# A change to a kernel

A Trainium2 kernel in raw Bass. Each change is traced through the code before it is run; then its result is given, and at the end why.

## The inputs

From the reference program:

~~~python
D_MODEL = 2048
BATCH = 1
SEQ = 512
DEPTH = 1
A_HEADS = 8
A_HEAD_DIM = 64
A_WIDTH = A_HEADS * 2 * A_HEAD_DIM
B_HEADS = 8
B_HEAD_DIM = 128
B_WIDTH = B_HEADS * B_HEAD_DIM
B_GROUPS = ((128, 1), (512, 4), (2048, 16))
C_WIDTH = 1024
C_CONV = 3
N_BRANCH = 3
Q_BLOCK = 128
N_ALIBI = A_HEADS + len(B_GROUPS) * B_HEADS
RMS_EPS = 1e-6
SPLIT_SIZES = ([A_WIDTH] * 4
               + [B_WIDTH] * (3 * len(B_GROUPS))
               + [B_WIDTH]
               + [C_WIDTH] * 4
               + [N_BRANCH * D_MODEL])
N_IN = int(sum(SPLIT_SIZES))
SPLIT_POINTS = [int(v) for v in np.cumsum(SPLIT_SIZES)[:-1]]
kernel_name = "hybrid_diffattn_dilated_shortconv_gated_merge"
_drawn_inputs = setup_inputs
def setup_inputs(seed: int = 0) -> dict:
    key = jax.random.key(seed)
    ks = jax.random.split(key, 16)
    f32 = jnp.float32
    nrm = lambda k, shape, s: (jax.random.normal(k, shape, f32) * s).astype(f32)
    return {
        "x": nrm(ks[0], (BATCH, SEQ, D_MODEL), 1.0),
        "norm_g": 1.0 + nrm(ks[1], (DEPTH, D_MODEL), 0.02),
        "w_in": nrm(ks[2], (DEPTH, D_MODEL, N_IN), D_MODEL ** -0.5),
        "gate_b": nrm(ks[3], (DEPTH, N_BRANCH * D_MODEL), 0.02),
        "lambda_q1": nrm(ks[4], (DEPTH, A_HEAD_DIM), 0.1),
        "lambda_k1": nrm(ks[5], (DEPTH, A_HEAD_DIM), 0.1),
        "lambda_q2": nrm(ks[6], (DEPTH, A_HEAD_DIM), 0.1),
        "lambda_k2": nrm(ks[7], (DEPTH, A_HEAD_DIM), 0.1),
        "subln_g": 1.0 + nrm(ks[8], (DEPTH, 2 * A_HEAD_DIM), 0.02),
        "conv_w": nrm(ks[9], (DEPTH, C_CONV, C_WIDTH), C_CONV ** -0.5),
        "w_branch_a": nrm(ks[10], (DEPTH, A_WIDTH, D_MODEL), A_WIDTH ** -0.5),
        "w_branch_b": nrm(ks[11], (DEPTH, B_WIDTH, D_MODEL), B_WIDTH ** -0.5),
        "w_branch_c": nrm(ks[12], (DEPTH, C_WIDTH, D_MODEL), C_WIDTH ** -0.5),
        "w_out": nrm(ks[13], (DEPTH, D_MODEL, D_MODEL), D_MODEL ** -0.5),
        "final_g": 1.0 + nrm(ks[14], (D_MODEL,), 0.02),
    }
def setup_inputs(seed=0):
    import zlib
    import numpy as np
    out = dict(_drawn_inputs(seed))
    spreads = {}
    factors = {'norm_g': 3.526,
     'gate_b': 8.0,
     'lambda_q1': 2.884,
     'lambda_k1': 7.938,
     'lambda_q2': 8.0,
     'lambda_k2': 3.275,
     'subln_g': 8.0,
     'final_g': 2.784}
    for name, (base, spread) in spreads.items():
        noise = np.random.default_rng([zlib.crc32(name.encode()), seed]).standard_normal(out[name].shape)
        drawn = base * np.exp(spread * noise) if base else spread * noise
        out[name] = __import__('jax').numpy.asarray(drawn.astype(out[name].dtype))
    for name, factor in factors.items():
        out[name] = (out[name] * factor).astype(out[name].dtype)
    return out
~~~

## The kernel

This version passes the check below. Parts that the changes do not touch are left out, as marked.

~~~python
import math
from contextlib import ExitStack
import concourse.bass as bass
from concourse import mybir
P = 128
D = 2048
T = 512
KT = D // P
HEADS = 8
HU = 8 * P
RING = 3
NBLK1, NHU1 = 18, 36
W1 = HEADS * NHU1
# ... lines 14 to 19 left out
C_MA, C_M0, C_M12, C_ID, C_ONE, C_SL = 0, 512, 512 + 515, 1283, 1283 + 128, 1283 + 256
C_END = C_SL + 4 * HEADS
S_G, S_SUB, S_CONV = 0, 16, 17
S_END = 41
TO_LINE, TO_LINE_1 = 24, 8
AQ, AK, AV, AZ, Q0, K0, Q1, K1, Q2, K2, V0, V1, V2, BZ, CB, CC, CX, CZ = range(NBLK1)
PRODUCTS, STEPS = 7, 28
QUADS_G, QUADS_O = 6, 2
GROUPS, NU = 12, 4
# ... lines 29 to 35 stand in the diff
CHAIN = [ON_X, ON_Z, ON_X, ON_Y, ON_X, ON_Z, ON_X]
FRESH = [True, True, False, True, False, False, False]
GIVES = [(0, 1, True), (3, -1, True), (1, 1, True), (0, 1, False), (3, -1, False), (1, 1, False), (2, -1, True)]
LAST_OF = {0: 3, 3: 4, 1: 5, 2: 6}
EVICT_AT = {6: 0, 10: 1, 14: 2, 18: 3, 22: 4, 26: 5}
TANH_AT = {20: 0, 24: 3}
S_ORDER = [2, 3, 0, 1]
# ... lines 43 to 50 stand in the diff
STAGED = SPLIT + [AV, V0, V1, V2]
TURN_P, TURN_V = [5, 8, 11, 14], [7, 10, 13]
TURN_SPLIT = [0, 1, 2, 3, 4, 5, 7, 8, 11, 14]
SPLIT_AT = (0, 8, 10)
FIRST_UNITS = [(0, 0), (1, 0), (0, 1), (1, 1)]
X_LOADS = [(0, 1), (1, 1)] + [(k, 2) for k in range(2, KT, 2)]
WARM = 22
SQ_ROUNDS = [range(0, 6), range(6, 11), range(11, KT)]
X_ADDS = KT - 1
def program(nc, wst, wg, wb, wo, x_t, x_tok, cols_d, rows_d, lam_d, const_d, out_d):
    f32, f32r = mybir.dt.float32, mybir.dt.float32r
    ALU, ACT, AX = mybir.AluOpType, mybir.ActivationFunctionType, mybir.AxisListType
    y_dram = nc.dram_tensor("y_dram", (3 * HEADS, P, T), f32, kind="Internal").ap()
    g_dram = nc.dram_tensor("g_dram", (3, 4, P, D), f32, kind="Internal").ap()
    s_dram = nc.dram_tensor("s_dram", (HEADS, 4, P, HU), f32, kind="Internal").ap()
    with ExitStack() as ctx:
        def sb_in(c):
            return lambda name, shape, dt=f32: c.enter_context(nc.sbuf_tensor(name, shape, dt))
        def sem(name):
            return ctx.enter_context(nc.semaphore(name))
# ... lines 71 to 80 left out
        raw = [sb(f"raw{i}", [P, HU]) for i in range(RING)]
        w_hi = [sb(f"w_hi{i}", [P, HU], f32r) for i in range(RING)]
        w_lo = [sb(f"w_lo{i}", [P, HU], f32r) for i in range(RING)]
        with ExitStack() as c1:
            s1 = sb_in(c1)
            act_hi, act_lo = s1("act_hi", [P, KT, T], f32r), s1("act_lo", [P, KT, T], f32r)
            ssum = s1("ssum", [P, 4, HU])
# ... lines 88 to 115 left out
            slopes = s1("slopes", [P, 4 * HEADS])
# ... lines 117 to 129 left out
        with ExitStack() as c2:
# ... lines 131 to 134 left out
            kb = s2("kb", [P, 12 * 1024])
            gin = s2("gin", [P, 8, C])
            s2("pad4", [P, 16])
            rows = s2("rows", [P, D])
        with ExitStack() as c3:
            s3 = sb_in(c3)
            s3("below3", [P, 2 * KT * T])
            tb_f = s3("tb_f", [P, 12 * 1024])
            kb_r = s3("kb_r", [P, 12 * 1024], f32r)
# ... lines 144 to 150 stand in the diff
        t3 = b12
        f1, f2, f4 = [part(tb_f, n) for n in (1, 2, 5)]
        f3 = act_lo_f[:, 0:8, H:T]
        operands_g = [b11, t1, t2, b21, t3, b22, t4]
        y_parts = [[tile[:, 4096 * n:4096 * (n + 1)].rearrange("p (k q) -> p k q", k=8) for n in at]
                   for tile, at in ((tb, (0, 1)), (kb_r, (1, 2)))] + [[act_hi[:, 0:8, :], act_hi[:, 8:16, :]]]
        y_raw = kb[:, 0:4096].rearrange("p (k q) -> p k q", k=8)
        merged = act_lo_f[:, :, :].rearrange("p (s k) q -> p s (k q)", s=4)
        m_t = tb_f[:, 0:8192].rearrange("p (k q) -> p k q", k=KT)
        flat_hi = act_hi[:, :, :].rearrange("p k q -> p (k q)")
        flat_gin = gin[:, :, :].rearrange("p k q -> p (k q)")
        o11 = [part(tb, 4), part(tb, 5)]
        o_t1, o_t2, o_t4 = [[part(kb_r, n), part(kb_r, n + 1)] for n in (0, 2, 4)]
        o_t3 = [part(gin_r, n) for n in (0, 1)]
        o21, o22 = [[part(flat_hi, n), part(flat_hi, n + 1)] for n in (0, 2)]
        operands_o = [o11, o_t1, o_t2, o21, o_t3, o22, o_t4]
        g1f, g4f, g3f = part(kb, 3), part(kb, 5), part(flat_gin, 1)
        m11, m12 = [m_t[:, 0:8, h * H:(h + 1) * H] for h in range(2)]
        m21, m22 = [m_t[:, 8:16, h * H:(h + 1) * H] for h in range(2)]
        res = merged
        pb = [ctx.enter_context(nc.psum_tensor(f"proj{i}", [P, T], f32)) for i in range(RING)]
        sc_ps = [ctx.enter_context(nc.psum_tensor(f"sc_ps{i}", [P, T], f32)) for i in range(2)]
        tr_ps = [ctx.enter_context(nc.psum_tensor(f"tr_ps{i}", [P, T], f32)) for i in range(2)]
        o_ps = ctx.enter_context(nc.psum_tensor("o_ps", [P, T], f32))
        pairs = [sc_ps, tr_ps, [o_ps, pb[0]], [pb[1], pb[2]]]
        sets = [sc_ps + tr_ps, [o_ps] + pb]
        cols_in, lam_ones_in, const_in = sem("cols_in"), sem("lam_ones_in"), sem("const_in")
# ... lines 178 to 185 stand in the diff
        y_stored = [sem(f"y_stored{b}") for b in range(3)]
        g_stored = [sem(f"g_stored{b}") for b in range(8)]
        out_stored = sem("out_stored")
        hi_done, lo_done, pe_used = sem("hi_done"), sem("lo_done"), sem("pe_used")
        evac_done = sem("evac_done")
        xh_done, xl_done = sem("xh_done"), sem("xl_done")
        xsq_done, xacc_add, ss_done, std_done = sem("xsq_done"), sem("xacc_add"), sem("ss_done"), sem("std_done")
        warm_set = sem("warm_set")
        rcol_done, rrow_done = sem("rcol_done"), sem("rrow_done")
        sq_split = sem("sq_split")
        qh_done, ql_done, t_hi = sem("qh_done"), sem("ql_done"), sem("t_hi")
        m15_hi, m15_lo = sem("m15_hi"), sem("m15_lo")
        lam_sum, lam_exp, lam_set, lam_bc = sem("lam_sum"), sem("lam_exp"), sem("lam_set"), sem("lam_bc")
        s_ready, s_free = sem("s_ready"), sem("s_free")
        t_ready, t_free = sem("t_ready"), sem("t_free")
# ... lines 201 to 207 stand in the diff
        o_got, sq_done, g_done = sem("o_got"), sem("sq_done"), sem("g_done")
        fsum_done, froot_done, fcol_done = sem("fsum_done"), sem("froot_done"), sem("fcol_done")
        fin_v, fin_s = sem("fin_v"), sem("fin_s")
        dve_step = sem("dve_step")
        block = ctx.enter_context(nc.Block())
        def natural(ap):
            return ap
        def by_class(ap):
            return ap.rearrange("p (b c) -> p c b", c=4)
        def as_class(ap):
            return ap.rearrange("p (c b) -> p c b", c=4)
        @block.sync
        def _(sp):
            def load_w(slot, n):
                src = wst[n, :, :] if isinstance(n, int) else wst[bass.ds(n, 1), :, :].rearrange("o p f -> p (o f)")
                sp.dma_start(raw[slot][:, :], src).then_inc(raw_in[slot], 16)
            sp.dma_start(cols[:, :], cols_d).then_inc(cols_in, 16)
            for g, (k, n) in enumerate(X_LOADS):
                if k in SPLIT_AT:
                    load_w(SPLIT_AT.index(k), SPLIT_AT.index(k))
                sp.dma_start(x_raw[:, k:k + n, :], x_t[k:k + n, :, :].rearrange("k p t -> p k t")).then_inc(x_in[g], 16)
            sp.dma_start(masks[:, :], const_d[:, 0:C_ID]).then_inc(const_in, 16)
            sp.dma_start(ident[:, :], const_d[:, C_ID:C_ID + P]).then_inc(const_in, 16)
            sp.dma_start(slopes[:, :], const_d[:, C_SL:C_END]).then_inc(const_in, 16)
            with sp.Fori(1, W1 // RING) as i:
                for s in range(RING):
                    sp.wait_ge(lo_done, RING * i + s - RING + 1)
                    load_w(s, RING * i + s)
            def load_ring(x, src):
                sp.dma_start(raw[x % RING][:, :], src).then_inc(raw_in[x % RING], 16)
            def ring_free(x):
# ... lines 239 to 259 stand in the diff
                b, cg = divmod(g, 4)
                sp.dma_start(gin[:, 4 * (g % 2):4 * (g % 2) + 4, :],
                             g_dram[b, :, :, C * cg:C * (cg + 1)].rearrange("s p q -> p s q")).then_inc(gin_in[g % 2], 16)
# ... lines 263 to 292 stand in the diff
                for u in range(NU):
                    ring_free(X_B + NU * g + u)
                    load_ring(X_B + NU * g + u, wb[g, u, :, :])
                    if g < 2 and u == 3:
                        for n in range(4 * g, 4 * g + 4):
                            sp.wait_ge(g_stored[n], 16 * QUADS_G)
                        load_gates(g)
                    if g >= 2 and u == 2:
                        if g < 6:
                            sp.wait_ge(m_got, 4 * (g - 1))
                        else:
                            sp.wait_ge(m_added, 4 * (g - 5))
                        load_gates(g)
                    if g == 2 and u == 0:
                        sp.wait_ge(ylo_done, 8)
                        load_y(2)
                    if g == 3 and u == 0:
                        sp.dma_start(rows[:, :], rows_d[0:1, 3 * D:4 * D].to_broadcast([P, D])).then_inc(grow_in, 16)
            for q in range(QUADS_O):
                for n in range(STEPS):
                    p, u = divmod(n, NU)
                    x = X_O + STEPS * q + n
                    ring_free(x)
                    load_ring(x, wo[NU * q + u, (W11, None, None, W12, None, None, W22)[p], :, :] if p in (0, 3, 6) else
                              s_dram[NU * q + u, (None, W22, W11, None, W21, W12, None)[p], :, :])
            def store(sem_, count, s, lo, hi):
                sp.wait_ge(sem_, count)
                sp.dma_start(out_d[s, :, lo:hi], res[:, s, lo:hi]).then_inc(out_stored, 16)
# ... lines 321 to 326 left out
            sp.wait_ge(out_stored, 16 * 6)
        @block.tensor
        def _(pe):
            pe.sem_inc(pe_used, RING)
            def three(out, w_h, w_l, a_h, a_l, first, last, shared=False):
                nc.tensor.matmul(out, w_h, a_h, start=first, stop=False, skip_group_check=shared)
                nc.tensor.matmul(out, w_h, a_l, start=False, stop=False, skip_group_check=shared)
                return nc.tensor.matmul(out, w_l, a_h, start=False, stop=last, skip_group_check=shared)
            def multiply(bank, slot, m_hi, m_lo, k0, first, last, fresh=False, between=None):
                for k in range(8):
# ... lines 337 to 341 left out
                    end = three(pb[bank][:, :], w_hi[slot][:, ws], w_lo[slot][:, ws], m_hi[:, k0 + k, :],
                                m_lo[:, k0 + k, :], first and k == 0, last and k == 7)
# ... lines 344 to 348 left out
            def scores_a(i, q):
# ... lines 350 to 357 left out
                end.then_inc(s_ready, 1)
# ... lines 359 to 373 left out
            def squares_a(i):
# ... lines 375 to 377 left out
                nc.tensor.matmul(sc_ps[0][:, :], ones_r[:, :], sq_lo[:, :], start=False, stop=True).then_inc(s_ready, 1)
            def scores_b(i, c):
# ... lines 380 to 388 left out
                end.then_inc(s_ready, 1)
# ... lines 390 to 407 left out
            def first_blocks():
                pe.wait_ge(warm_set, 1)
                for _ in range(WARM):
                    nc.tensor.matmul(o_ps[:, 0:P], rstd[:, 0:P], rstd[:, 0:P], start=True, stop=True)
                for n, (w, half) in enumerate(FIRST_UNITS):
                    pe.wait_ge(evac_done, w + 1)
                    pe.wait_ge(lo_done, n + 1)
# ... lines 415 to 431 left out
            def blocks(i, first):
                for w in range(first, NBLK1):
                    pe.wait_ge(evac_done, NBLK1 * i + (w + 1))
                    pe.wait_ge(lo_done, NHU1 * i + (2 * w + 1))
# ... lines 436 to 447 left out
                    pe.wait_ge(lo_done, NHU1 * i + (2 * w + 2))
# ... lines 449 to 469 left out
            with pe.Fori(1, HEADS) as i:
                blocks(i, 0)
            def product(r, operand, banks, p, free=None, between=None):
                hi, lo = operand
                for u in range(NU):
                    pe.wait_ge(lo_done, r + NU * p + u + 1)
# ... lines 476 to 486 left out
            def free_g(q, p):
                if CHAIN[p] == ON_X:
                    back = (q - 1, 5) if p == 0 else (q, {2: 0, 4: 2, 6: 4}[p])
                elif CHAIN[p] == ON_Z:
# ... lines 491 to 493 left out
                return (got, [evicted(*back, s) for s in range(2)]) if back[0] >= 0 else None
            for q in range(QUADS_G):
                for p in range(PRODUCTS):
                    if q == 0 and p in (1, 2, 4):
                        pe.wait_ge(comb_lo, {1: 1, 2: 2, 4: 4}[p])
                    product(R_G + STEPS * q, operands_g[p], pairs[(q + CHAIN[p]) % 3], p, free_g(q, p))
# ... lines 500 to 506 left out
            for g in range(GROUPS):
# ... lines 508 to 510 left out
                for u in range(NU):
                    r = R_B + NU * g + u
                    pe.wait_ge(lo_done, r + 1)
                    slot = r % RING
                    for s in range(4):
                        if u == 0:
                            if g == 0:
                                pe.wait_ge(got, evicted(QUADS_G - 1, (5, 3)[s // 2], s % 2))
                            elif g == 1:
                                pe.wait_ge(got, evicted(QUADS_G - 1, 6, 1))
# ... lines 521 to 536 left out
            def free_o(q, p):
# ... lines 538 to 541 left out
                elif CHAIN[p] == ON_Z:
# ... lines 543 to 545 left out
                elif q == 0:
# ... lines 547 to 550 left out
            for q in range(QUADS_O):
                for p in range(PRODUCTS):
# ... lines 553 to 555 left out
                    product(R_O + STEPS * q, operands_o[p], banks, p, free_o(q, p), turn_last if q == p == 0 else None)
        @block.scalar
        def _(act):
# ... lines 559 to 561 left out
            for b in range(3):
                act.sem_inc(y_stored[b], 16)
            def split_hi(slot_raw, slot_w, used, loads):
                act.wait_ge(raw_in[slot_raw], 16 * loads)
                act.wait_ge(pe_used, used)
                nc.scalar.activation(w_hi[slot_w][:, :], raw[slot_raw][:, :], ACT.Copy).then_inc(hi_done, 1)
            def hi_of(r, src):
                act.wait_ge(pe_used, r + 1)
                nc.scalar.activation(w_hi[r % RING][:, :], src, ACT.Copy).then_inc(hi_done, 1)
            def hi_ring(r, x):
                act.wait_ge(raw_in[x % RING], 16 * (W1 // RING + x // RING + 1))
                hi_of(r, raw[x % RING][:, :])
# ... lines 574 to 596 stand in the diff
            def split_1(i, t):
                split_hi(t % RING, t % RING, NHU1 * i + (t + RING + 1), (NHU1 // RING) * i + (t // RING + 2))
            def square_x(k):
                act.wait_ge(xl_done, k + 1)
                nc.scalar.activation(x_raw[:, k, :], x_raw[:, k, :], ACT.Square).then_inc(xsq_done, 1)
            act.wait_ge(cols_in, 16)
            for k in range(KT):
                if k in SPLIT_AT:
                    n = SPLIT_AT.index(k)
# ... lines 606 to 635 left out
            def store_y(i, b, tile):
                act.dma_start(y_dram[bass.ds(i + HEADS * b, 1), :, :].rearrange("o p q -> p (o q)"), tile[:, :]).then_inc(y_stored[b], 16)
            def head(i):
                fresh, last = isinstance(i, int) and i == 0, isinstance(i, int) and i == HEADS - 1
                def split(t):
                    if last and t >= NHU1 - RING:
# ... lines 642 to 644 left out
                for w in range(NBLK1):
# ... lines 646 to 659 left out
                    if last and w == 13:
                        comb_high(1, t1[0], f1, (comb_sum, 1))
                    if last and w == 16:
                        comb_high(2, t2[0], f2, (o_free, 2 * HEADS + 1))
# ... lines 664 to 670 left out
                        turned(i, 0, v_hi[:, :, :], 4)
                    if 3 <= w < 7:
                        q = w - 3
                        turned(i, 1 + q, pt_a[0][:, 0:q + 1, q * P:(q + 1) * P], q + 1)
                    if 11 <= w < 15:
                        c = w - 11
                        turned(i, TURN_P[c], pt_b[0][:, :, c, :], 4)
                    if 2 <= w < 6 and not (fresh and w == 2):
                        q = w - 2
# ... lines 680 to 690 stand in the diff
                        act.wait_ge(o_free, 2 * i + 2)
                        nc.scalar.activation(sq_a[:, :], o_a[:, :], ACT.Square)
                        nc.scalar.activation(sq_hi[:, :], o_a[:, :], ACT.Square).then_inc(sq_ready, 1)
                    if w == 8:
                        act.wait_ge(s_free, 9 * i + 6)
                        nc.scalar.activation(inv_a[:, :], sq_a[:, :], ACT.Sqrt).then_inc(sd_ready, 1)
                    if w == 9:
                        act.wait_ge(y_ready, 2 * i + 1)
                        store_y(i, 0, y_a)
# ... lines 700 to 702 left out
                    if w == CZ:
                        act.wait_ge(y_ready, 2 * i + 2)
                        store_y(i, 2, y_c)
            head(0)
            with act.Fori(1, HEADS - 1) as i:
                head(i)
            head(HEADS - 1)
            GATE_ORDER = [0, 3, 1, 2]
            def tanh_gate(q, d):
                for s in range(2):
                    act.wait_ge(got, evicted(q, LAST_OF[d], s))
                    nc.scalar.activation(gin[:, 2 * d + s, :], gin[:, 2 * d + s, :], ACT.Tanh, scale=0.5).then_inc(gate_done, 1)
            def store_gate(q, d):
                b, cg = q // 2, 2 * (q % 2) + d // 2
                for s in range(2):
                    act.wait_ge(gate_done, 8 * q + 2 * GATE_ORDER.index(d) + s + 1)
# ... lines 719 to 723 left out
            for q in range(QUADS_G):
                for n in range(RING if q == 0 else 0, STEPS):
# ... lines 726 to 742 left out
                    if q == QUADS_G - 1 and 16 <= n < 20:
# ... lines 744 to 748 left out
            for g in range(GROUPS):
                for u in range(NU):
                    hi_ring(R_B + NU * g + u, X_B + NU * g + u)
                    if (g, u) == (0, 0):
                        tanh_gate(QUADS_G - 1, 1)
                    if (g, u) == (0, 1):
                        store_gate(QUADS_G - 1, 1)
                    if (g, u) == (0, 3):
                        tanh_gate(QUADS_G - 1, 2)
                    if (g, u) == (1, 0):
                        store_gate(QUADS_G - 1, 2)
# ... lines 760 to 777 left out
            for q in range(QUADS_O):
                for n in range(STEPS):
                    hi_ring(R_O + STEPS * q + n, X_O + STEPS * q + n)
# ... lines 781 to 806 left out
            square_out(QUADS_O - 1, 1)
            act.wait_ge(fsum_done, 1)
            nc.scalar.activation(fcol[:, 2:4], fcol[:, 2:4], ACT.Sqrt, scale=1.0 / D, bias=eps[:, :]).then_inc(froot_done, 1)
            act.wait_ge(fcol_done, 1)
            act.wait_ge(g_done, 8 + 2 + 2)
            nc.scalar.activation(res[:, 3, :], res[:, 3, :], ACT.Copy, scale=fcol[:, 3:4]).then_inc(fin_s, 1)
            square_out(QUADS_O - 1, 2)
            act.wait_ge(fsum_done, 2)
# ... lines 815 to 820 stand in the diff
            def link(ins):
                steps["n"] += 1
                ins.then_inc(dve_step, 1)
                done = steps["base"] + steps["n"]
                dve.wait_ge(dve_step, steps["per"] * steps["i"] + done if steps["per"] else done)
            def enter(i, per):
                steps.update(i=i, per=per, base=steps["base"] + steps["n"], n=0)
            def leave(count):
                assert steps["n"] == steps["per"], steps
                steps.update(base=steps["base"] + steps["per"] * count, n=0, i=0, per=0)
            tt, ts, stt = nc.vector.tensor_tensor, nc.vector.tensor_scalar, nc.vector.scalar_tensor_tensor
# ... lines 832 to 834 left out
            dve.sem_inc(t_free, 2)
            nc.vector.memset(rstd[:, :], 0.0).then_inc(warm_set, 1)
            nc.vector.memset(eps[:, :], EPS)
            def split_lo(slot_raw, slot_w, hi):
                dve.wait_ge(hi_done, hi)
                tt(w_lo[slot_w][:, :], raw[slot_raw][:, :], w_hi[slot_w][:, :].bitcast(f32), ALU.subtract).then_inc(lo_done, 1)
            def lo_of(r, src):
                dve.wait_ge(hi_done, r + 1)
# ... lines 843 to 866 stand in the diff
            def sum_out_units(i):
                dve.wait_ge(osum_in, 16 * (i + 1))
                link(tt(ssum[:, W22, :], ssum[:, W22, :], ssum[:, W21, :], ALU.add))
                tt(ssum[:, W21, :], ssum[:, W21, :], ssum[:, W11, :], ALU.add)
                link(tt(ssum[:, W11, :], ssum[:, W11, :], ssum[:, W22, :], ALU.add))
                tt(ssum[:, W12, :], ssum[:, W12, :], ssum[:, W11, :], ALU.add).then_inc(osum_done, 1)
            def split_1(i, t):
                split_lo(t % RING, t % RING, NHU1 * i + (t + RING + 1))
# ... lines 875 to 878 left out
            def add_square_x(k):
                dve.wait_ge(xsq_done, k + 1)
                if k == 1:
                    tt(xacc[:, :], x_raw[:, 0, :], x_raw[:, 1, :], ALU.add).then_inc(xacc_add, 1)
                elif k > 1:
                    dve.wait_ge(xacc_add, k - 1)
                    tt(xacc[:, :], xacc[:, :], x_raw[:, k, :], ALU.add).then_inc(xacc_add, 1)
            dve.wait_ge(cols_in, 16)
            for k in range(KT):
# ... lines 888 to 891 left out
                if k == 3:
                    dve.wait_ge(lam_ones_in, 16 * 2)
                    lam_v = lam_in[:, :].rearrange("o (a b d) -> o a b d", a=2, b=2)
                    link(tt(lam_w[:, :].rearrange("o (a d) -> o a d", a=2), lam_v[:, :, 0, :], lam_v[:, :, 1, :], ALU.mult))
                    nc.vector.reduce_sum(lam_s[:, 0:2], lam_w[:, :].rearrange("o (a d) -> o a d", a=2), AX.X).then_inc(lam_sum, 1)
                    ts(gsub[:, :], cols[:, S_SUB:S_SUB + 1], 1.0 - LAM_INIT, None, ALU.mult)
                if k == 8:
                    dve.wait_ge(lam_exp, 1)
                    link(tt(lam_s[:, 6:7], lam_s[:, 2:3], lam_s[:, 3:4], ALU.subtract))
                    ts(lam_s[:, 4:5], lam_s[:, 6:7], LAM_INIT, None, ALU.add).then_inc(lam_set, 1)
# ... lines 902 to 918 left out
            def combine_h(w):
                if w == 10:
                    dve.wait_ge(osum_stored, 16 * HEADS)
                    link(tt(f1, as_f32[11][0], as_f32[12][0], ALU.subtract))
                if w == 11:
                    link(tt(f1, f1, as_f32[11][1], ALU.add))
                if w == 12:
                    tt(f1, f1, as_f32[12][1], ALU.subtract).then_inc(comb_sum, 1)
# ... lines 927 to 929 left out
                if w == 14:
                    tt(f2, f2, as_f32[22][1], ALU.subtract).then_inc(comb_sum, 1)
# ... lines 932 to 936 left out
                if w == 17:
                    tt(f4, f4, as_f32[21][1], ALU.subtract).then_inc(comb_sum, 1)
            classed = {Q0, Q1, K1, Q2, K2, V1, V2}
            def scale_block(i, w):
                late = isinstance(i, int) and i == 0 and w == 0
                dve.wait_ge(pe_used, NHU1 * i + (2 * w + 2 + late + RING))
                if w in classed:
                    ins = tt(as_class(blk[w][:, :]), by_class(pb[w % RING][:, :]), by_class(rstd[:, :]), ALU.mult)
                else:
                    ins = tt(blk[w][:, :], pb[w % RING][:, :], rstd[:, :], ALU.mult)
                ins.then_inc(evac_done, 1)
            def bias_a(i, q):
                n = P * (q + 1)
                dve.wait_ge(s_ready, 9 * i + (q + 1))
                if q:
                    dve.wait_ge(p_ready, 8 * i + q)
                for m in range(2):
                    end = stt(sc_a[:, m, 0:n], masks[:, C_MA + T - n:C_MA + T], slope[:, 0:1], sc_ps[m][:, 0:n], ALU.mult, ALU.add)
# ... lines 955 to 958 left out
            def norm_a(i, q):
# ... lines 960 to 962 left out
                link(tt(rsum[:, 1:2], rsum[:, 1:2], lam_col[:, :], ALU.mult))
                link(ts(tmp_a[:, 0:n], sc_a[:, 1, 0:n], rsum[:, 1:2], None, ALU.mult))
                stt(pr[:, 0:n], sc_a[:, 0, 0:n], rsum[:, 0:1], tmp_a[:, 0:n], ALU.mult, ALU.subtract).then_inc(p_ready, 1)
            def bias_b(i, c):
                dve.wait_ge(s_ready, 9 * i + (6 + c))
# ... lines 968 to 970 left out
                stt(sc[:, 0:T], masks[:, m0:m0 + T], slope[:, 1:2], sc_ps[0][:, :], ALU.mult, ALU.add)
                for g in (1, 2):
                    end = stt(sc[:, (3 + g) * P:(4 + g) * P], masks[:, C_M12 + (g - 1) * P:C_M12 + g * P],
                              slope[:, 1 + g:2 + g], sc_ps[1][:, (g - 1) * P:g * P], ALU.mult, ALU.add)
# ... lines 975 to 982 left out
            def turned(i, idx, hi_part, dst, n):
                dve.wait_ge(t_hi, len(TURN_SPLIT) * i + (TURN_SPLIT.index(idx) + 1))
                tt(dst, tr_ps[idx % 2][:, 0:n * P].rearrange("p (n q) -> p n q", n=n), hi_part.bitcast(f32),
# ... lines 986 to 989 left out
            def split_block(i, w):
                dve.wait_ge(qh_done, len(SPLIT) * i + (SPLIT.index(w) + 1))
                tt(qk_lo[w][:, :], blk[w][:, :], qk_hi[w][:, :].bitcast(f32), ALU.subtract).then_inc(ql_done, 1)
            def silu(i, idx, w):
                dve.wait_ge(th_ready, 3 * i + (idx + 1))
                link(stt(blk[w][:, :], th[:, :], 1.0, blk[w][:, :], ALU.add, ALU.mult))
            def head(i):
                fresh, last = isinstance(i, int) and i == 0, isinstance(i, int) and i == HEADS - 1
                def split(t):
                    if last and t >= NHU1 - RING:
                        lo_g(0, t - (NHU1 - RING))
                    else:
                        split_1(i, t)
                link(nc.vector.tensor_copy(slope[:, :], slopes[:, bass.ds(4 * i, 4)]))
                link(nc.vector.tensor_copy(taps[:, :], cols[:, bass.ds(3 * i + S_CONV, 3)]))
                for w in range(NBLK1):
                    if 3 <= w < 7 and not (fresh and w == 3):
# ... lines 1007 to 1015 stand in the diff
                        sum_out_units(i)
                    if last:
                        combine_h(w)
                    if fresh and w == 3:
                        bias_a(i, 0)
                        norm_a(i, 0)
                    if fresh and w == 0:
                        reciprocal_root()
# ... lines 1024 to 1033 left out
                    if w == 9:
# ... lines 1035 to 1037 left out
                        dve.wait_ge(y_stored[0], 16 * i + 16)
                        stt(y_a[:, :], o_a[:, :], 0.5, blk[AZ][:, :], ALU.mult, ALU.mult).then_inc(y_ready, 1)
# ... lines 1040 to 1057 left out
                    if w == 7:
# ... lines 1059 to 1061 left out
                        tt(sq_lo[:, :], sq_a[:, :], sq_hi[:, :].bitcast(f32), ALU.subtract).then_inc(sq_split, 1)
                    if w == 8:
                        dve.wait_ge(s_ready, 9 * i + 5)
                        ts(sq_a[:, :], sc_ps[0][:, :], 1.0 / P, EPS, ALU.mult, ALU.add).then_inc(s_free, 1)
                    if w == 15:
                        dve.wait_ge(o_ready, 2 * i + 2)
                        dve.wait_ge(y_stored[1], 16 * i + 16)
                        dve.wait_ge(y_stored[2], 16 * i + 16)
                        stt(y_b[:, :].rearrange("p (b c) -> p b c", c=4), o_ps[:, :].rearrange("p (c b) -> p b c", c=4), 0.5,
                            blk[BZ][:, :].rearrange("p (b c) -> p b c", c=4), ALU.mult, ALU.mult).then_inc(o_free, 1)
                    if w == CX:
                        dve.wait_ge(evac_done, NBLK1 * i + (RING + CX + 1))
                        link(tt(u[:, 2:T + 2], blk[CC][:, :], blk[CX][:, :], ALU.mult))
                        link(ts(blk[CC][:, :], u[:, 2:T + 2], taps[:, 2:3], None, ALU.mult))
                        link(stt(blk[CC][:, :], u[:, 1:T + 1], taps[:, 1:2], blk[CC][:, :], ALU.mult, ALU.add))
                        link(stt(blk[CC][:, :], u[:, 0:T], taps[:, 0:1], blk[CC][:, :], ALU.mult, ALU.add))
                        link(tt(blk[CC][:, :], blk[CC][:, :], blk[CB][:, :], ALU.mult))
                    if w == CZ:
                        silu(i, 2, CZ)
                        dve.wait_ge(y_stored[2], 16 * i + 16)
                        dve.wait_ge(y_stored[1], 16 * i + 32)
                        stt(y_c[:, :], blk[CC][:, :], 0.5, blk[CZ][:, :], ALU.mult, ALU.mult).then_inc(y_ready, 1)
# ... lines 1084 to 1087 left out
            with dve.Fori(1, HEADS - 1) as i:
                enter(i - 1, links)
                head(i)
                leave(HEADS - 2)
            head(HEADS - 1)
            def take_g(q, p):
                d, sign, first = GIVES[p]
                dve.wait_ge(pe_used, RING + R_G + STEPS * q + NU * (p + 1))
                if p == 0:
                    dve.wait_ge(brow_in, 16 * (q + 1))
                if q == 0 and p == 0:
                    dve.wait_ge(y_stored[1], 16 * (HEADS + 1))
                    dve.wait_ge(y_stored[2], 16 * (HEADS + 1))
                for s in range(2):
# ... lines 1102 to 1108 left out
                    else:
                        dve.wait_ge(got, evicted(q, GIVES.index((d, sign, True)), s))
                        other = tile
                    stt(tile, bank[:, :], scale, other, ALU.mult, ALU.add).then_inc(got, 1)
            def low_y(b, n):
                dve.wait_ge(yhi_done, 4 * b + n + 1)
                ks = slice(2 * n, 2 * n + 2)
                tt(y_parts[b][1][:, ks, :], y_raw[:, ks, :], y_parts[b][0][:, ks, :].bitcast(f32), ALU.subtract).then_inc(ylo_done, 1)
            for q in range(QUADS_G):
                for n in range(STEPS):
                    if q or n >= RING:
# ... lines 1120 to 1133 stand in the diff
                    if q == 0 and n == 4:
                        dve.wait_ge(comb_sum, 4)
                        comb_low(t2[1], f2, t2[0], 2)
                    if q == 0 and n == 8:
                        comb_low(t4[1], f4, t4[0], 3)
                    if q == 0 and n == 10:
                        comb_low(t3[1], f3, t3[0], 4)
                    if n in EVICT_AT:
                        take_g(q, EVICT_AT[n])
                    if q == QUADS_G - 1 and 17 <= n < 21:
                        low_y(0, n - 17)
            def take_group(g):
                b, cg = divmod(g, 4)
                dve.wait_ge(pe_used, RING + R_B + NU * (g + 1))
                dve.wait_ge(gin_in[g % 2], 16 * (g // 2 + 1))
                for s in S_ORDER:
                    tile, to = gin[:, 4 * (g % 2) + s, :], merged[:, s, C * cg:C * (cg + 1)]
                    stt(to if b == 0 else tile, tile, 1.0, sets[g % 2][s][:, :], ALU.add, ALU.mult).then_inc(m_got, 1)
                if b:
                    for s in S_ORDER:
# ... lines 1154 to 1157 left out
                        tt(to, to, tile, ALU.add).then_inc(m_added, 1)
            for g in range(GROUPS):
                for n in range(NU):
                    lo_of(R_B + NU * g + n, raw[(X_B + NU * g + n) % RING][:, :])
                    if n == 2:
                        if g == 0:
                            take_g(QUADS_G - 1, 6)
# ... lines 1165 to 1169 left out
                    if (g, n) == (11, 1):
                        dve.wait_ge(m_copied, 8)
                        tt(g1f, m11, m12, ALU.subtract).then_inc(comb_sum, 1)
                    if (g, n) == (11, 3):
                        comb_low(o11[1], m11, o11[0], 5)
            def take_o(q, p):
                d, sign, first = GIVES[p]
                dve.wait_ge(pe_used, RING + R_O + STEPS * q + NU * (p + 1))
                if first:
                    dve.wait_ge(res_in[2 * q + d % 2], 16)
                for s in range(2):
# ... lines 1181 to 1185 left out
                    stt(tile, bank[:, :], 0.5 * sign, tile, ALU.mult, ALU.add).then_inc(o_got, 1)
            SQ_ORDER = [0, 3, 1, 2]
            def times_g(q, d):
                for s in range(2):
                    dve.wait_ge(sq_done, 8 * q + 2 * SQ_ORDER.index(d) + s + 1)
                    b, cg = 2 * (d % 2) + s, 2 * q + d // 2
                    tt(res[:, b, C * cg:C * (cg + 1)], res[:, b, C * cg:C * (cg + 1)], rows[:, C * cg:C * (cg + 1)],
                       ALU.mult).then_inc(g_done, 1)
            for q in range(QUADS_O):
                for n in range(STEPS):
                    lo_of(R_O + STEPS * q + n, raw[(X_O + STEPS * q + n) % RING][:, :])
# ... lines 1197 to 1214 left out
                    elif n == 6:
                        take_o(q, 0)
                    if q == 0 and n == 11:
                        tt(g3f, m22, m12, ALU.subtract).then_inc(comb_sum, 1)
                    if q == 0 and n == 12:
                        dve.wait_ge(comb_sum, 7)
                        link(tt(g4f, g3f, m11, ALU.add))
                        tt(g4f, g4f, m21, ALU.subtract).then_inc(comb_sum, 1)
# ... lines 1223 to 1252 left out
def kernel(**inputs):
# ... lines 1254 to 1256 left out
    def get(name):
        return np.ascontiguousarray(inputs[name])
# ... lines 1259 to 1269 left out
    slopes = 2.0 ** (-8.0 * np.arange(1, 4 * HEADS + 1) / (4 * HEADS))
    for h in range(HEADS):
        const[:, C_SL + 4 * h] = -slopes[h] / SCALE_A
        for g in range(3):
            const[:, C_SL + 4 * h + 1 + g] = -slopes[HEADS + g * HEADS + h] / SCALE_B
    def units(w, half):
        return w[half * 8 * P:(half + 1) * 8 * P].reshape(8, P, -1, P).transpose(2, 1, 0, 3).reshape(-1, P, HU)
    w_in = get("w_in")[0]
    wi = [units(w_in, half) for half in range(2)]
    nb = HEADS
    order = [0, nb, 2 * nb, 3 * nb]
# ... lines 1281 to 1286 left out
    wst = np.empty((W1, P, HU), np.float32)
    n = 0
    for h in range(HEADS):
# ... lines 1290 to 1295 left out
    def quarters(w):
        r = w.reshape(2, NU, 2, P, -1, 2, C)
        return np.ascontiguousarray(r.transpose(4, 5, 0, 1, 3, 2, 6)).reshape(-1, 4, NU, P, HU)
    wg = np.ascontiguousarray(quarters(w_in[:, g0:]).transpose(0, 1, 3, 2, 4)).reshape(QUADS_G, 4, P, NU * HU)
    wo = np.ascontiguousarray(quarters(get("w_out")[0]).transpose(0, 2, 1, 3, 4)).reshape(QUADS_O * NU, 4, P, HU)
    wb = np.concatenate([np.ascontiguousarray(get(f"w_branch_{x}")[0].reshape(NU, 2, P, 4, C).transpose(3, 0, 2, 1, 4))
                         for x in "abc"]).reshape(GROUPS, NU, P, HU)
    x_t = np.ascontiguousarray(get("x")[0].T).reshape(KT, P, T)
    x_tok = get("x")[0].reshape(T // P, P, D)
    cols = np.concatenate([
        get("norm_g")[0].reshape(KT, P).T,
        get("subln_g")[0].reshape(P, 1),
        get("conv_w")[0].reshape(3, HEADS, P).transpose(2, 1, 0).reshape(P, 24)], axis=1)
    rows = np.concatenate([get("gate_b")[0], get("final_g")]).reshape(1, 4 * D)
    lam = np.stack([get(f"lambda_{x}")[0] for x in ("q1", "k1", "q2", "k2")]).reshape(1, 256)
    arrays = {"wst": wst, "wg": wg, "wb": wb, "wo": wo, "x_t": x_t, "x_tok": x_tok,
              "cols_d": np.ascontiguousarray(cols), "rows_d": rows, "lam_d": lam, "const_d": const}
    nc = bacc.Bacc("TRN2", target_bir_lowering=False, num_devices=1, dynamic_dma_scratch_size=1024)
    args = [nc.dram_tensor(k, a.shape, mybir.dt.from_np(a.dtype), kind="ExternalInput").ap() for k, a in arrays.items()]
    args.append(nc.dram_tensor("out_0", (T // P, P, D), mybir.dt.float32, kind="ExternalOutput").ap())
# ... lines 1316 to 1318 left out
~~~

## The check

Each version is built for the chip and then run in the instruction-level simulator with its race detector on. The run must end, and the outputs must be finite and agree with the reference within bounds. A version can fail by a data race, a semaphore race, a deadlock, NaN or inf, wrong values, a read of memory that it has not written, or a refusal by the build. The simulator fills memory that was never written with NaN and refuses most reads of bytes that still belong to an earlier tile.

## Change 1, to the kernel above

~~~diff
--- before.py
+++ after.py
@@ -29,7 +29,8 @@
 R_G = W1
 R_B = R_G + QUADS_G * STEPS
 R_O = R_B + GROUPS * NU
-X_B = 8 * QUADS_G
+RING_G = 3 * NU
+X_B = RING_G * QUADS_G
 X_O = X_B + GROUPS * NU
 W11, W12, W21, W22 = range(4)
 ON_X, ON_Z, ON_Y = range(3)
@@ -43,8 +44,8 @@
 R1, R3, R2, R4 = range(4)
 def evicted(q, p, s):
     return 2 * PRODUCTS * q + 2 * p + s + 1
-def summed(kind, q, u):
-    return 16 * q + 4 * kind + u + 1
+def summed(kind, q):
+    return 16 * {R1: 3 * q + 1, R2: 3 * q + 2, R4: 3 * q + 3, R3: q + 1}[kind]
 def spot(s):
     return S_ORDER.index(s)
 SPLIT = [AQ, AK, Q0, K0]
@@ -144,7 +145,7 @@
             gin_r = s3("gin_r", [P, 4 * 1024], f32r)
         def part(tile, n):
             return tile[:, n * 2048:(n + 1) * 2048].rearrange("p (k q) -> p k q", k=8)
-        k2, k3, k1 = [[kb[:, 4096 * n + HU * u:4096 * n + HU * (u + 1)] for u in range(NU)] for n in range(3)]
+        sum_a, sum_b = [[kb[:, 4096 * n + HU * u:4096 * n + HU * (u + 1)] for u in range(NU)] for n in (2, 1)]
         b11, b12 = [[t[:, 0:8, h * H:(h + 1) * H] for t in (act_hi, act_lo)] for h in range(2)]
         b21, b22 = [[t[:, 8:16, h * H:(h + 1) * H] for t in (act_hi, act_lo)] for h in range(2)]
         t1, t2, t4 = [[part(tb, n) for n in at] for at in ((0, 1), (3, 2), (4, 5))]
@@ -178,8 +179,8 @@
         x_in = [sem(f"x_in{i}") for i in range(len(X_LOADS))]
         res_in = [sem(f"res_in{i}") for i in range(4)]
         raw_in = [sem(f"raw_in{i}") for i in range(RING)]
-        k1_in = [sem(f"k1_in{i}") for i in range(NU)]
-        k2_in, k3_in = sem("k2_in"), sem("k3_in")
+        a_in, b_in = [[sem(f"{n}_in{i}") for i in range(NU)] for n in "ab"]
+        a_sum, b_sum = [[sem(f"{n}_sum{i}") for i in range(NU)] for n in "ab"]
         brow_in, grow_in = sem("brow_in"), sem("grow_in")
         yraw_in, gin_in = sem("yraw_in"), [sem(f"gin_in{i}") for i in range(2)]
         osum_in, osum_done, osum_stored = sem("osum_in"), sem("osum_done"), sem("osum_stored")
@@ -201,7 +202,7 @@
         o_ready, o_free = sem("o_ready"), sem("o_free")
         biased, exp_done, p_ready = sem("biased"), sem("exp_done"), sem("p_ready")
         th_ready, sq_ready, sd_ready, y_ready = sem("th_ready"), sem("sq_ready"), sem("sd_ready"), sem("y_ready")
-        sum_done, got, gate_done = sem("sum_done"), sem("got"), sem("gate_done")
+        got, gate_done = sem("got"), sem("gate_done")
         comb_sum, comb_hi, comb_lo = sem("comb_sum"), sem("comb_hi"), sem("comb_lo")
         yhi_done, ylo_done = sem("yhi_done"), sem("ylo_done")
         m_got, m_added, m_turned, m_copied = sem("m_got"), sem("m_added"), sem("m_turned"), sem("m_copied")
@@ -239,21 +240,17 @@
                 if x < RING:
                     sp.wait_ge(lo_done, W1 - RING + x + 1)
                 elif x < X_B + RING:
-                    q, n = divmod(x - RING, 8)
-                    if n < NU:
-                        sp.wait_ge(sum_done, summed(R4, q, n))
-                    else:
-                        sp.wait_ge(lo_done, R_G + STEPS * q + 24 + n - NU + 1)
+                    q, n = divmod(x - RING, RING_G)
+                    sp.wait_ge(lo_done, R_G + STEPS * q + 12 * (n // NU) + n % NU + 1)
                 else:
                     sp.wait_ge(lo_done, R_B + x - RING - X_B + 1)
-            def load_k1(q, u):
-                sp.dma_start(k1[u], wg[q, W11, :, HU * u:HU * (u + 1)]).then_inc(k1_in[u], 16)
-            def load_12(q, u):
-                ring_free(8 * q + u)
-                load_ring(8 * q + u, wg[q, W12, :, HU * u:HU * (u + 1)])
-            def load_22(q, u):
-                ring_free(8 * q + NU + u)
-                load_ring(8 * q + NU + u, wg[q, W22, :, HU * u:HU * (u + 1)])
+            def load_part(q, n, kind):
+                ring_free(RING_G * q + n)
+                load_ring(RING_G * q + n, wg[q, kind, :, HU * (n % NU):HU * (n % NU + 1)])
+            def load_a(q, u):
+                sp.dma_start(sum_a[u], wg[q, W22, :, HU * u:HU * (u + 1)]).then_inc(a_in[u], 16)
+            def load_b(q, u):
+                sp.dma_start(sum_b[u], wg[q, W21, :, HU * u:HU * (u + 1)]).then_inc(b_in[u], 16)
             def load_y(b):
                 sp.dma_start(y_raw, y_dram[HEADS * b:HEADS * (b + 1), :, :].rearrange("k p t -> p k t")).then_inc(yraw_in, 16)
             def load_gates(g):
@@ -263,30 +260,31 @@
             sp.wait_ge(o_ready, 2 * HEADS)
             sp.wait_ge(y_stored[0], 16 * (HEADS + 1))
             for u in range(NU):
-                load_k1(0, u)
+                load_a(0, u)
+            for u in range(NU):
+                load_b(0, u)
             for q in range(QUADS_G):
-                for u in range(3):
-                    load_12(q, u)
+                for n in range(NU):
+                    load_part(q, n, W11)
                 if q:
                     sp.wait_ge(got, evicted(q - 1, 6, 1))
                 sp.dma_start(rows[:, 0:2 * C], rows_d[0:1, 2 * C * q:2 * C * (q + 1)].to_broadcast([P, 2 * C])).then_inc(brow_in, 16)
-                sp.wait_ge(sum_done, summed(R2, q, NU - 1))
-                if q < QUADS_G - 1:
-                    sp.dma_start(kb[:, 0:4096], wg[q + 1, W22, :, :]).then_inc(k2_in, 16)
-                else:
+                for n in range(NU, 2 * NU):
+                    load_part(q, n, W12)
+                if q == QUADS_G - 1:
                     for b in range(3):
                         sp.wait_ge(y_stored[b], 16 * (HEADS + 1))
                     load_y(0)
-                load_12(q, 3)
-                for u in range(3):
-                    load_22(q, u)
+                for n in range(2 * NU, 3 * NU - 1):
+                    load_part(q, n, W22)
                 if q < QUADS_G - 1:
-                    sp.wait_ge(lo_done, R_G + STEPS * q + 20)
-                    sp.dma_start(kb[:, 4096:8192], wg[q + 1, W21, :, :]).then_inc(k3_in, 16)
+                    for u in range(NU):
+                        sp.wait_ge(lo_done, R_G + STEPS * q + 16 + u + 1)
+                        load_b(q + 1, u)
                     for u in range(NU):
                         sp.wait_ge(lo_done, R_G + STEPS * q + 20 + u + 1)
-                        load_k1(q + 1, u)
-                load_22(q, 3)
+                        load_a(q + 1, u)
+                load_part(q, 3 * NU - 1, W22)
             sp.wait_ge(ylo_done, 4)
             load_y(1)
             for g in range(GROUPS):
@@ -574,23 +572,20 @@
             def hi_g(q, n):
                 p, u = divmod(n, NU)
                 r = R_G + STEPS * q + n
-                if p == 0:
-                    act.wait_ge(k1_in[u], 16 * (q + 1))
-                    hi_of(r, k1[u])
-                elif p == 1:
-                    act.wait_ge(sum_done, summed(R1, q, u))
-                    hi_of(r, k2[u])
+                if p == 1:
+                    act.wait_ge(a_sum[u], summed(R1, q))
+                    hi_of(r, sum_a[u])
                 elif p == 2:
-                    act.wait_ge(sum_done, summed(R2, q, u))
-                    hi_of(r, k1[u])
+                    act.wait_ge(a_sum[u], summed(R2, q))
+                    hi_of(r, sum_a[u])
                 elif p == 4:
-                    act.wait_ge(sum_done, summed(R3, q, u))
-                    hi_of(r, k3[u])
+                    act.wait_ge(b_sum[u], summed(R3, q))
+                    hi_of(r, sum_b[u])
                 elif p == 5:
-                    act.wait_ge(sum_done, summed(R4, q, u))
-                    hi_of(r, k1[u])
+                    act.wait_ge(a_sum[u], summed(R4, q))
+                    hi_of(r, sum_a[u])
                 else:
-                    hi_ring(r, 8 * q + (u if p == 3 else NU + u))
+                    hi_ring(r, RING_G * q + NU * (p // 3) + u)
             def comb_high(n, dst, src, ready):
                 act.wait_ge(*ready)
                 nc.scalar.activation(dst, src, ACT.Copy).then_inc(comb_hi, 1)
@@ -680,11 +675,6 @@
                         exps(i, q, sc, [(m * T, m * T + P * (q + 1)) for m in range(2)], SCALE_A)
                     if 10 <= w < 14:
                         exps(i, 4 + w - 10, sc, [(0, 6 * P)], SCALE_B)
-                    if last and w == 14:
-                        act.wait_ge(s_ready, 9 * HEADS)
-                        act.wait_ge(y_ready, 2 * HEADS - 1)
-                        act.dma_start(kb[:, 0:4096], wg[0, W22, :, :]).then_inc(k2_in, 16)
-                        act.dma_start(kb[:, 4096:8192], wg[0, W21, :, :]).then_inc(k3_in, 16)
                     if w in (AZ, BZ, CZ):
                         tanh_half(i, w)
                     if w == 7:
@@ -815,6 +805,23 @@
             nc.scalar.activation(fcol[:, 0:2], fcol[:, 0:2], ACT.Sqrt, scale=1.0 / D, bias=eps[:, :]).then_inc(froot_done, 1)
             act.wait_ge(fcol_done, 2)
             nc.scalar.activation(res[:, 0, 0:3 * C], res[:, 0, 0:3 * C], ACT.Copy, scale=fcol[:, 0:1]).then_inc(fin_s, 1)
+        @block.gpsimd
+        def _(pool):
+            def sum_units(q, kind):
+                buf, part, done = {R1: (sum_a, W21, a_sum), R2: (sum_a, W11, a_sum), R4: (sum_a, W12, a_sum), R3: (sum_b, W11, b_sum)}[kind]
+                for u in range(NU):
+                    if kind == R1:
+                        pool.wait_ge(a_in[u], 16 * (q + 1))
+                    elif kind == R3:
+                        pool.wait_ge(b_in[u], 16 * (q + 1))
+                    else:
+                        pool.wait_ge(lo_done, R_G + STEPS * q + {R2: NU, R4: 2 * NU}[kind] + u + 1)
+                    pool.dma_start(buf[u], wg[q, part, :, HU * u:HU * (u + 1)], accum_op=ALU.add).then_inc(done[u], 16)
+            for q in range(QUADS_G):
+                sum_units(q, R1)
+                sum_units(q, R2)
+                sum_units(q, R3)
+                sum_units(q, R4)
         @block.vector
         def _(dve):
             steps = {"base": 0, "n": 0, "i": 0, "per": 0}
@@ -843,24 +850,8 @@
                 tt(w_lo[r % RING][:, :], src, w_hi[r % RING][:, :].bitcast(f32), ALU.subtract).then_inc(lo_done, 1)
             def lo_g(q, n):
                 p, u = divmod(n, NU)
-                src = (k1[u], k2[u], k1[u], raw[(8 * q + u) % RING][:, :], k3[u], k1[u], raw[(8 * q + NU + u) % RING][:, :])[p]
+                src = {1: sum_a[u], 2: sum_a[u], 4: sum_b[u], 5: sum_a[u]}.get(p, raw[(RING_G * q + NU * (p // 3) + u) % RING][:, :])
                 lo_of(R_G + STEPS * q + n, src)
-            def add_units(kind, q, u):
-                if kind == R1:
-                    if u == 0:
-                        dve.wait_ge(k2_in, 16 * (q + 1))
-                        dve.wait_ge(k3_in, 16 * (q + 1))
-                    ins = tt(k2[u], k2[u], k3[u], ALU.add)
-                elif kind == R3:
-                    dve.wait_ge(k1_in[u], 16 * (q + 1))
-                    ins = tt(k3[u], k3[u], k1[u], ALU.add)
-                elif kind == R2:
-                    dve.wait_ge(sum_done, summed(R1, q, u))
-                    ins = tt(k1[u], k1[u], k2[u], ALU.add)
-                else:
-                    dve.wait_ge(sum_done, summed(R2, q, u))
-                    ins = tt(k1[u], k1[u], raw[(8 * q + u) % RING][:, :], ALU.add)
-                ins.then_inc(sum_done, 1)
             def comb_low(dst, whole, hi, n):
                 dve.wait_ge(comb_hi, n)
                 tt(dst, whole, hi.bitcast(f32), ALU.subtract).then_inc(comb_lo, 1)
@@ -1007,9 +998,6 @@
                         norm_a(i, w - 3)
                     if 11 <= w < 15:
                         norm_b(i, w - 11)
-                    if last and w == 17:
-                        for n in range(NU):
-                            add_units(R1, 0, n)
                     if not (fresh and w < 2):
                         split(2 * w)
                     if w == 7:
@@ -1120,14 +1108,6 @@
                         lo_g(q, n)
                     if q and n == 2:
                         take_g(q - 1, 6)
-                    if n < 4:
-                        add_units(R3, q, n)
-                    if 4 <= n < 8:
-                        add_units(R2, q, n - 4)
-                    if 12 <= n < 16:
-                        add_units(R4, q, n - 12)
-                    if 24 <= n and q < QUADS_G - 1:
-                        add_units(R1, q + 1, n - 24)
                     if q == 0 and n == 3:
                         link(stt(f3, f2, -1.0, as_f32[11][0], ALU.mult, ALU.subtract))
                         tt(f3, f3, as_f32[11][1], ALU.subtract).then_inc(comb_sum, 1)
~~~

### Trace

1. The diff in order.
   - Constants: `RING_G = 12`, `X_B = 72` (was 48). `summed` becomes per-slot multiples of 16.
   - Views of `kb`: `sum_a` = columns 8192:12288 (old `k1`), `sum_b` = 4096:8192 (old `k3`). Of the views of `kb`, only `y_raw` still uses 0:4096 (old `k2`).
   - Semaphores: `a_in`, `b_in`, `a_sum`, `b_sum` (16) replace seven, `sum_done` among them.
   - SP: a new `ring_free` formula, `load_part`, `load_a`, `load_b`, and a new loop order.
   - ACT: `hi_g` takes p = 0, 3, 6 from `raw`, the rest from `sum_a`/`sum_b`. The early loads at `w == 14` go.
   - Pool: a new block of accumulating DMAs.
   - DVE: `lo_g` sources change. `add_units` and all its calls go.

2. Algebra. Old: R1 = W22+W21, R2 = R1+W11, R4 = R2+W12, R3 = W21+W11. New: `load_a` puts in W22, and Pool adds W21, then W11, then W12 to `sum_a`. `load_b` puts in W21, and Pool adds W11 once. The association of each sum is unchanged. Products 0, 3, 6 take W11, W12, W22: before they came from `k1` and the ring, now from ring parts n//4 = 0, 1, 2. `NU * (p // 3) + u` gives 0..3, 4..7, 8..11. The values agree.

3. Ring indices. `hi_ring` expects 16*(96 + x//3 + 1) on slot x%3. The slots have had 96 loads each from W1 = 288 units, so x=0 wants 16*97, the 97th load. X_B = 72 and X_O = 120 are multiples of 3 and there are exactly 72 loads in six quads (4+4+3+1 each), so x stays consecutive on SP.
   `ring_free(x)` for x=3: (q,n)=(0,0), lo_done R_G+1. x=7: n=4, 12+0+1=13, the first unit of p=3, which read x=4. x=11: n=8, 24+0+1=25, p=6, u=0, which read x=8. x=12: n=9, gives 26, p=6, u=1. x=74, the last in that branch: (5,11) gives 24+3+1=28. x=75 takes the last branch with R_B+0+1, and that unit read x=72. Each wait names the reader of the same slot.

4. First units in the last head. Lines 642 to 644 are left out, but the DVE twin calls `lo_g(0, t - 33)` at t=33..35. These now need x=0..2. `ring_free(0..2)` waits for lo_done 286, 287, 288, met by `split_1(7, 30..32)`, which come before t=33. Before them SP waits for `o_ready` 16 and `y_stored[0]` 144, which also guarded the old `k1` load that the same units needed. The eight `load_a`/`load_b` starts have no wait of their own. No cycle arises.

5. Does the removed ACT guard leave `sum_b`'s first load unprotected over phase-1 tiles? The old wait was `s_ready` 72 and `y_ready` 15, plus ACT order to w=14. SP's `y_stored[0]` 144 follows `store_y(7, 0)`, which waits for `y_ready` 15. `o_ready` 16 is the last head's second output on PE; its inputs pass through the last `norm_b` on DVE and `turned` at w=14 on ACT. Matmuls complete in program order, so the last `s_ready` precedes it. The new guard is at least as late. The layout lines are left out, but the same bytes were overwritten earlier before.

6. Accumulate order on `sum_a[u]`, since the Trainium skill's DMA page warns that an accumulate holds nothing between its read and its write. R1 of quad 0 waits `a_in[u]` 16, the full load. ACT for p=1 waits `a_sum[u]` 16*1. R2 waits lo_done R_G+4+u+1: the lo of p=1, which waited for hi_done, which waited for R1 to land. So both reads and the earlier accumulate are behind it. ACT for p=2 waits 32. R4 waits R_G+8+u+1, the p=2 readers. ACT for p=5 waits 48. In quad 3 the values are 160, 176, 192; in quad 5, 256, 272, 288, that is 18 increments of 16. Only one DMA per `a_sum[u]` is ever in flight, so no partial count of another can meet a wait.

7. Refill. `load_a(q+1, u)` waits lo_done R_G+28q+21+u, the p=5 reader of `sum_a[u]`, which implies that R4 landed. R1 of q+1 then waits 16*(q+2) on `a_in[u]`. `load_b(q+1, u)` waits R_G+28q+17+u, the p=4 reader, and R3 waits 16*(q+1) on `b_in[u]`; `b_sum[u]` reaches 16*(q+1). The last quad does no refill. Each byte has a writer before its first accumulate.

8. Deadlock through SP order. Quad q, middle trip: x=12q+3 waits only for lo of n=0. Then SP waits for `got` of `take_g(q - 1, 6)`, run on DVE at n=2 after `lo_g(q, 2)`, whose x=12q+2 is already loaded. `brow_in` follows and is needed at n=6, while n=4 and 5 need Pool's R1 of a load issued in quad q-1. x=12q+4..6 wait for n=1..3, and x=12q+7 for n=12, which reads x=12q+4. x=12q+8..10 wait for n=13..15, reading up to 12q+7. The refill waits on n=16..23 need R3 and R4, whose waits are on `b_in` and n=8..11. x=12q+11 waits for n=24, which reads x=12q+8. Pool's order R1, R2, R3, R4 never waits for something behind itself: R2 ends at lo n=7, and R3's input was loaded a quad earlier. No loop closes.

9. The lost `sum_done` wait before `load_y(0)`. It protected `k2` from overwrite. Now 0:4096 has no quad user, and the three `y_stored` waits remain. `y_parts[1]` on `kb_r` parts and `g1f`, `g4f` touch the old `k1`/`k3` columns, whose last readers are still p=4 and p=5 of quad 5, at the same instruction positions as before. `rows` for quad 0 is loaded later than before, not earlier.

10. Legality. The DMA page ties accumulate to a GpSimd-issued DMA, fp32 to fp32 here, SBUF destination [128, 1024], contiguous 4 KiB rows, each element named once. Nothing casts. The scratch is 1024 bytes: at 16 bytes a descriptor that is 64, against about nine per engine for a plain 128-partition copy. How the builder sizes the ring with that scratch is not stated, so some risk remains. Semaphores grow by nine, against the 256 on the core, of which some are reserved. Left-out lines could still name `sum_done`; nothing printed does. The removed DVE adds had no `link`, so step counts do not move.

11. Forecast. The riskiest new access is Pool's R2 accumulate onto `sum_a[u]`, read by ACT and DVE just before; `lo_done` at R_G+28q+NU+u+1 closes it. Ring numbering, refills and the first loads all close by count. What remains is the small descriptor scratch and unprinted lines, so a pass is expected.

Verdict before the run: it passes the check (chance of passing: 86 in 100).

### Result

The version passed the check. It also gave the right result on a Trainium2 chip.

## Why change 1 passed

A near version failed with a data race:

~~~text
RaceCondition: Single-core race (core 0)
WRITE(kb) without proper synchronization with prior op READ(y_a) that updates y_stored0 to 144, but this WRITE only waited on y_stored0 >= 128. Both are SDMA packets (numbered per (queue, engine) ring, over the whole run, in the order their producers registered them): prior is packets on HWDGE queue of Activation (qActDynamicHW) engines 0,1,2,3,4,5,6,7,8,9,10,11,12,13,14,15 (#39 on engine 0); current is packets on HWDGE queue of SP (qSPDynamicHW) engines 0,1,2,3,4,5,6,7,8,9,10,11,12,13,14,15 (#304 on engine 0): different DMA queues, and nothing but a waited semaphore orders packets across queu [cut]
[cut]
~~~

From that version to this one:

~~~diff
--- before.py
+++ after.py
@@ -259,5 +259,5 @@
                              g_dram[b, :, :, C * cg:C * (cg + 1)].rearrange("s p q -> p s q")).then_inc(gin_in[g % 2], 16)
             sp.wait_ge(o_ready, 2 * HEADS)
-            sp.wait_ge(y_ready, 2 * HEADS - 1)
+            sp.wait_ge(y_stored[0], 16 * (HEADS + 1))
             for u in range(NU):
                 load_a(0, u)
~~~

The easiest place to break is the first load into `kb`. `store_y(7, 0)` is a DMA on the ACT queue that reads `y_a`, and the message shows that `kb` shares bytes with `y_a`. `load_a(0, u)` and `load_b(0, u)` have no wait of their own, so what holds them behind that store is the SP line in front of them: `sp.wait_ge(y_stored[0], 16 * (HEADS + 1))`. `y_stored[0]` starts at 16 and gains 16 for each of eight stores, so 144 means that the last read of `y_a` has finished.

The near version waited for `y_ready` 15. That says only that DVE has written the last `y_a`. DVE itself waits for `y_stored[0]` at 16 * 7 + 16 = 128 before that write, which is likely the 128 in the message. The last store, Activation to 144, was unordered with the SP write. The deciding rule comes from the message and agrees with the DMA page: only a waited completion orders DMAs on different queues.

The kernel before the change has the same `y_stored[0]` line before `load_k1`. The later accumulates are held by `a_in`, `b_in` and the `lo_done` counts, and the readers by `a_sum` and `b_sum`.

The trace in hindsight. The forecast was right. Steps 6 and 7 hold for what comes after the first loads: each accumulate, reader and refill of a `kb` slot is ordered by count. That the first loads come after the last read of `y_a` rests on the `y_stored[0]` line. Step 5 names the right line, but credits it only with following `y_ready` 15; PE's last output it takes from `o_ready` 16. It asks about `sum_b` alone and never says that the store still reads `y_a`, the very fault of the near version. Steps 5 and 9 leaned on layout lines left out. The pass in the simulator and the right result on the chip settle step 10's doubts for this kernel: the accumulating DMAs build and run with the 1024-byte scratch, and no left-out line needed `sum_done`.

To carry over. When loads are moved behind a different guard and land on bytes that an outgoing DMA reads, check that the guard waits for that DMA's full completion count, here 144, and not merely for the compute write that fed it.
